# A change to a kernel

A Trainium2 kernel in raw Bass. Each change is traced through the code before it is run; then its result is given, and at the end why.

## The inputs

From the reference program:

~~~python
D_MODEL = 1024
BATCH = 1
SEQ = 512
DEPTH = 2
N_MIXERS = 4
HEAD_DIM = 64
ROPE_THETA = 10000.0
NORM_EPS = 1e-6
PLE_DIM = 256
Q_BLOCK = 128
NEG_INF = -1e30
DIFF_HEADS = D_MODEL // (2 * HEAD_DIM)
DIFF_VDIM = 2 * HEAD_DIM
DIFF_IN = 4 * DIFF_HEADS * HEAD_DIM + DIFF_HEADS * DIFF_VDIM
DIFF_OUT = DIFF_HEADS * DIFF_VDIM
DIFF_LAMBDA_STD = 0.1
NSA_HEADS = D_MODEL // HEAD_DIM
NSA_GROUPS = 4
NSA_CMP_LEN = 32
NSA_CMP_STRIDE = 16
NSA_CMP_HIDDEN = 128
NSA_SLC_BLOCK = 64
NSA_TOPN = 16
NSA_N_LOCAL = 2
NSA_WINDOW = 512
NSA_Q_CHUNK = 16
NSA_FORCE_BONUS = 1e4
NSA_IN = NSA_HEADS * HEAD_DIM + 6 * NSA_GROUPS * HEAD_DIM + 3 * NSA_HEADS
NSA_OUT = NSA_HEADS * HEAD_DIM
MOBA_HEADS = D_MODEL // HEAD_DIM
MOBA_BLOCK = 256
MOBA_TOPK = 3
MOBA_Q_CHUNK = 8
MOBA_IN = 3 * MOBA_HEADS * HEAD_DIM
MOBA_OUT = MOBA_HEADS * HEAD_DIM
DIL_PATTERNS = ((128, 1), (512, 4), (2048, 16))
DIL_HEADS = 8
DIL_Q_BLOCK = 64
DIL_IN = len(DIL_PATTERNS) * 3 * DIL_HEADS * HEAD_DIM
~~~

The reference program's inputs, by name, type and shape:

~~~text
x: float32 [1, 512, 1024]
p: float32 [2, 1, 512, 256]
positions: int32 [1, 512]
norm_gains: float32 [2, 4, 1024]
ple_norm_g: float32 [2, 1024]
ple_gate_w: float32 [2, 1024, 1024]
ple_proj_w: float32 [2, 256, 1024]
ffn_w_up: float32 [2, 1024, 5632]
ffn_conv_w: float32 [2, 3, 5632]
ffn_conv_b: float32 [2, 5632]
ffn_w_down: float32 [2, 2816, 1024]
diff_w_in: float32 [1, 1024, 3072]
diff_w_out: float32 [1, 1024, 1024]
diff_lam_q1: float32 [1, 64]
diff_lam_k1: float32 [1, 64]
diff_lam_q2: float32 [1, 64]
diff_lam_k2: float32 [1, 64]
diff_subln_g: float32 [1, 128]
nsa_w_in: float32 [1, 1024, 2608]
nsa_w_out: float32 [1, 1024, 1024]
nsa_ck_pos: float32 [1, 32, 64]
nsa_ck_w1: float32 [1, 32, 64, 128]
nsa_ck_w2: float32 [1, 128, 64]
nsa_cv_pos: float32 [1, 32, 64]
nsa_cv_w1: float32 [1, 32, 64, 128]
nsa_cv_w2: float32 [1, 128, 64]
moba_w_in: float32 [0, 1024, 3072]
moba_w_out: float32 [0, 1024, 1024]
dil_w_in: float32 [0, 1024, 4608]
dil_w_out: float32 [0, 512, 1024]
~~~

## The kernel

This version passes the check below. Parts that the changes do not touch are left out, as marked.

~~~python
from contextlib import ExitStack, contextmanager
import math
import numpy as np
import concourse.bass as bass
import concourse.mybir as mybir
F32 = mybir.dt.float32
F32R = mybir.dt.float32r
BF16 = mybir.dt.bfloat16
I32 = mybir.dt.int32
ALU = mybir.AluOpType
ACT = mybir.ActivationFunctionType
AX = mybir.AxisListType
P = 128
SEQ = 512
D = 1024
TT = SEQ // P
KT = D // P
HEAD = 64
HALF = D // 2
LAYERS = 2
# ... lines 21 to 39 left out
RAW = 4
PARTS = 4
PLAN, _at = {}, 0
for _name, _n in (("v", 8), ("qk", 2 * DIFF_HEADS), ("out0", 8), ("up0", 2 * FT), ("down0", FT),
# ... lines 44 to 46 left out
    PLAN[_name] = _at
# ... lines 48 to 51 left out
GAINS = 5
# ... lines 53 to 60 left out
        self.engine, self.sem, self.base, self.n = engine, sem, 0, 0
# ... lines 62 to 71 left out
        before = self.base + self.n
# ... lines 73 to 77 left out
def trunk(nc, x_in, w_in, const_in, gain_in, conv_in, subln_in, lam_in, pos_in, pT_in, w1_in,
          cpos_in, w2_in, out):
    ctx = ExitStack()
    with ctx:
# ... lines 82 to 84 left out
        nT_hi = sb("nT_hi", [P, KT, SEQ], F32R)
        nT_lo = sb("nT_lo", [P, KT, SEQ], F32R)
        w_raw = [sb(f"w_raw{i}", [P, D]) for i in range(RAW)]
# ... lines 88 to 92 left out
        g_post = sb("g_post", [P, D])
# ... lines 94 to 104 left out
        neg_lam = sb("neg_lam", [P, 1])
        lam = sb("lam", [P, 4])
        y0 = sb("y0", [P, TT, HALF])
        nm = sb("nm", [P, TT, 2])
        sums = sb("sums", [P, 2, TT, 2])
        st1 = sb("st1", [P, 4])
        osum = sb("osum", [P, 3, TT])
        coef = sb("coef", [P, 2, TT])
        st2 = sb("st2", [P, 2, TT, 2])
        cst = sb("cst", [P, 3, TT * GHEADS])
        def overlay(*parts):
            with ExitStack() as on:
                return [sb(*part, on=on) for part in parts]
        const, pos_i, ang, turn, xn0, red, lam_v, lam_p = overlay(
            ("const", [P, C_ALL], F32), ("pos_i", [P, SEQ], I32), ("ang", [P, SEQ], F32),
            ("turn", [P, SEQ], F32), ("xn0", [P, TT, D], F32), ("red", [P, SEQ], F32), ("lam_v", [P, 4, HEAD], F32), ("lam_p", [P, 2, HEAD], F32))
        (V, oT0_hi, oT0_lo, qT0, qT1, kT0, kT1, sh, t1, pr, amix, pT, o_raw, o_nrm, o_sq) = overlay(
            ("V", [P, TT, D], F32), ("oT0_hi", [P, KT, SEQ], F32R), ("oT0_lo", [P, KT, SEQ], F32R),
            ("qT0", [P, SEQ], F32), ("qT1", [P, SEQ], F32), ("kT0", [P, SEQ], F32), ("kT1", [P, SEQ], F32),
            ("sh", [P, SEQ], F32), ("t1", [P, SEQ], F32),
            ("pr", [P, 2, SEQ], F32), ("amix", [P, 2, SEQ], F32), ("pT", [P, 2, SEQ], F32),
            ("o_raw", [P, TT, P], F32), ("o_nrm", [P, TT, P], F32), ("o_sq", [P, TT, P], F32))
        qT, kT = [qT0, qT1], [kT0, kT1]
        hT_hi, hT_lo = overlay(("hT_hi", [P, FT, SEQ], F32R), ("hT_lo", [P, FT, SEQ], F32R))
        room = ("xn", [P, D], F32)
        xn, pe_raw, pe_hi, pe_lo, sg = overlay(
            room, ("pe_raw", [P, 2, SEQ], F32), ("pe_hi", [P, 2, SEQ], F32R), ("pe_lo", [P, 2, SEQ], F32R),
            ("sg", [P, TT, HALF], F32))
        keep1 = [("oT1_hi", [P, KT, SEQ], F32R), ("oT1_lo", [P, KT, SEQ], F32R),
                 ("kcmp", [P, GROUPS, N_PAD], F32), ("kc", [P, GROUPS, 2, N_PAD], F32R), ("Vblk", [P, GROUPS, GHEADS * HEAD], F32),
                 ("gates", [P, TT, 3 * D // HEAD], F32)]
        (_, oT1_hi, oT1_lo, kcmp, kc, Vblk, gates, w1k, w1v, KR, VR, hid_k, hid_v, w2, cbias, gT, ksh, kt1) = overlay(
            ("room_cmp", *room[1:]), *keep1, ("w1k", [P, CMP_LEN // 2, CMP_HIDDEN], F32), ("w1v", [P, CMP_LEN // 2, CMP_HIDDEN], F32),
            ("KR", [P, CMP_STRIDE // 2, GROUPS + 1, N_PAD], F32), ("VR", [P, CMP_STRIDE // 2, GROUPS + 1, N_PAD], F32),
            ("hid_k", [P, GROUPS, N_PAD], F32), ("hid_v", [P, GROUPS, N_PAD], F32),
            ("w2", [P, 2, HEAD], F32), ("cbias", [P, 2], F32), ("gT", [P, SEQ], F32),
            ("ksh", [HEAD, SEQ], F32), ("kt1", [HEAD, SEQ], F32))
        (_, _, _, _, _, _, _, cm, Vg, vT, Kh, Kl, Q0, Q1, Q2, Q3, gp, gpT, sc, pc, pcT,
         og) = overlay(
            ("room_group", *room[1:]), *[("again_" + n, s, d) for n, s, d in keep1],
            ("cm", [P, 2, TT * N_PAD], F32),
            ("Vg", [P, TT, P + HEAD], F32), ("vT", [P, SEQ], F32),
            ("Kh", [P, 2, SEQ], F32R), ("Kl", [P, 2, SEQ], F32R),
            ("Q0", [P, SEQ], F32R), ("Q1", [P, SEQ], F32R), ("Q2", [P, SEQ], F32R), ("Q3", [P, SEQ], F32R),
            ("gp", [P, 2, 2, SEQ], F32), ("gpT", [P, 2, 2, SEQ], F32),
            ("sc", [P, TT, GHEADS, N_PAD], F32), ("pc", [P, TT, GHEADS, N_PAD], F32),
            ("pcT", [P, TT, P], F32),
            ("og", [P, TT, P], F32))
        Q = [Q0, Q1, Q2, Q3]
        gsh, gt1 = xn[:, 0:SEQ], xn[:, SEQ:2 * SEQ]
        opair = y0
        oc = y0[:, 2:4, :].rearrange("p a n -> p (a n)").rearrange("p (t h n) -> p t h n", t=TT, h=GHEADS)
        banks_a = ctx.enter_context(nc.psum_tensor("banks_a", [P, 4, 512], F32))
        banks_b = ctx.enter_context(nc.psum_tensor("banks_b", [P, 4, 512], F32))
        A, B = [banks_a[:, n, :] for n in range(4)], [banks_b[:, n, :] for n in range(4)]
        names = """
        x_in0 x_in1 x_in2 x_in3 consts_in gain_in gpost_in conv_in lamv_in pos_in sub_in
        w_in0 w_in1 w_in2 w_in3 w_hi_done w_lo_done units_done tile_done
        consts_ready rope_in rope_tab lam_sum lam_exp lam_ready
        std_done xn_done xT_done nhi_done nlo_done x_updated
        ysq_done y0_done ystd_done xfirst_done v_done
        qrope_done krope_done scores_done negmax_done probs_done mix_done mixT_done ovar_done orinv_done pT_done pv_done
        oraw_done onrm_done oT_done oThi_done oTlo_done
        aff_done gateconv_done conv_done gelu_done h_done hhi_done hlo_done
        ple_in pehi_done pelo_done sig_done xhalf_done
        cmpw_in kr_done shifted_done gsig_done gatesT_done hid_done gelc_done kv_done kvc_done kchi_done kclo_done pad_ready cm_in
        groupkv_done ghi_done glo_done gkx_done vT_done vTt_done vg_done
        csc_done cexp_in cexp_done cp_done cpT_done cpTc_done coc_done oc_done
        gscores_done gnegmax_done gprobs_done gT_done gpTa_done gpTv_done gpv_done
        oread_done opair_done goT_done goThi_done goTlo_done
        out_done chain_act chain_dve chain_pool
        """.split()
        S = {n: ctx.enter_context(nc.semaphore(n)) for n in names}
        block = ctx.enter_context(nc.Block())
        def tok(t):
            return slice(t * P, (t + 1) * P)
        def side(m):
            return slice(m * HEAD, (m + 1) * HEAD)
        def by_token(cols, odd):
            return cols.rearrange("p (n j o) -> p o j n", j=CMP_STRIDE // 2, o=2)[:, odd, :, :]
        def xT_banks(q, t):
            if q == 0:
                return ((A[0], A[1]), (A[2], A[3]), (B[0], B[1]), (B[2], B[3]))[t]
            return (B[2], B[3]) if t == TT - 1 else (B[0], B[1])
        def normed(q, t):
# ... lines 190 to 199 stand in the diff
                    sp.dma_start(w_raw[r][:, :], w_in[bass.ds(i * RAW + r, 1), :, :].rearrange("a p n -> (a p) n"))\
                        .then_inc(S[f"w_in{r}"], 16)
            for u in range(UNITS // RAW * RAW, UNITS):
                sp.wait_ge(S["w_lo_done"], PARTS * (u + 1 - RAW))
                sp.dma_start(w_raw[u % RAW][:, :], w_in[u, :, :]).then_inc(S[f"w_in{u % RAW}"], 16)
            for t in range(TT):
                sp.wait_ge(S["x_updated"], 4 * (3 * LAYERS - 1) + t + 1)
                sp.dma_start(out[:, t, :], x[:, t, :]).then_inc(S["out_done"], 16)
            sp.wait_ge(S["out_done"], 16 * TT)
        @block.gpsimd
        def _(pool):
            chain = Chain(pool, S["chain_pool"])
            link = chain.link
            for n, c in enumerate((-0.5, 1.5)):
                link(pool.memset(coef[:, n, :], c))
            def low(k, slot, u1):
                pool.wait_ge(S["w_hi_done"], u1)
                for part in range(PARTS):
                    cols = slice(part * D // PARTS, (part + 1) * D // PARTS)
                    pool.tensor_tensor(w_lo[slot][:, cols], w_raw[k % RAW][:, cols], w_hi[slot][:, cols].bitcast(F32),
                                       ALU.subtract).then_inc(S["w_lo_done"], 1)
            def lows(start, end):
                whole = (end - start) // RING
                with pool.Fori(0, whole) as i:
                    for k in range(RING):
                        low(start + k, (start + k) % RING, start + i * RING + (k + 1))
                for u in range(start + whole * RING, end):
                    low(u, u % RING, u + 1)
            def o_normed(h):
                pool.wait_ge(S["ovar_done"], h + 1)
                v, e, y = osum[:, 0, :], osum[:, 1, :], osum[:, 2, :]
                link(pool.tensor_tensor(v, v, coef[:, 0, :], ALU.mult))
                for n in range(NEWTON):
                    link(pool.tensor_tensor(e, y, y, ALU.mult))
                    link(pool.tensor_tensor(e, e, v, ALU.mult))
                    link(pool.tensor_tensor(e, e, coef[:, 1, :], ALU.add))
                    last = pool.tensor_tensor(y, y, e, ALU.mult)
                    if n < NEWTON - 1:
                        link(last)
                last.then_inc(S["orinv_done"], 1)
                pool.wait_ge(S["orinv_done"], h + 1)
                pool.wait_ge(S["oraw_done"], h + 1)
                pool.tensor_tensor(o_nrm[:, :, :], o_raw[:, :, :], y.unsqueeze(2).broadcast_to([P, TT, P]),
                                   ALU.mult).then_inc(S["onrm_done"], 1)
            ahead = PLAN["qk"] + RING + 4
            lows(0, ahead)
            with chain.loop(0, (DIFF_HEADS - 2) // 2, 2 * (4 * NEWTON)) as i:
                for p in range(2):
                    u = ahead + 2 * p
                    low(u, u % RING, u + 4 * i + 1)
                    o_normed(2 * i + p)
                    low(u + 1, (u + 1) % RING, u + 4 * i + 2)
            o_normed(DIFF_HEADS - 2)
            o_normed(DIFF_HEADS - 1)
            lows(ahead + 2 * (DIFF_HEADS - 2), UNITS)
        @block.scalar
        def _(act):
            chain = Chain(act, S["chain_act"])
            link = chain.link
            def signal(ins, name, value):
                ins.then_inc(S[name], 1)
                act.wait_ge(S[name], value)
            def w_high(u, i=0, per=0):
                if u >= UNITS:
                    return
                if u >= RING:
                    act.wait_ge(S["units_done"], u + 1 - RING + per * i)
                act.wait_ge(S[f"w_in{u % RAW}"], 16 * (u // RAW + 1) + 16 * (per // RAW) * i)
                act.activation(w_hi[u % RING][:, :], w_raw[u % RAW][:, :], ACT.Copy).then_inc(S["w_hi_done"], 1)
            def square(src, accum, spare):
                return act.activation(spare, src, ACT.Square, scale=D ** -0.5, accum_out=accum)
            def root(q, t):
                signal(act.activation(std[:, t:t + 1], ss[:, 1, t:t + 1], ACT.Sqrt, bias=ss[:, 0, t:t + 1]), "std_done",
                       4 * q + t + 1)
            def root_table():
                act.activation(std[:, TT:TT + 1], eps[:, :], ACT.Sqrt)
            def first_stats(t):
                link(square(x[:, t, 0:HALF], ss[:, 2, t:t + 1], y0[:, t, :]))
                link(act.activation(ss[:, 0, t:t + 1], ss[:, 2, t:t + 1], ACT.Identity, bias=eps[:, :]))
# ... lines 279 to 286 left out
            def nT_high(q, t):
                for b, bank in enumerate(xT_banks(q, t)):
                    act.wait_ge(S["xT_done"], 8 * q + 2 * t + b + 1)
                    signal(act.activation(nT_hi[:, 4 * b:4 * b + 4, tok(t)],
                                          bank.rearrange("p (k n) -> p k n", k=4), ACT.Copy),
                           "nhi_done", 8 * q + 2 * t + b + 1)
            def gains(q, r):
                if q:
                    act.wait_ge(S["nlo_done"], 8 * q)
                act.dma_start(g_pre[:, :], gain_in[GAINS * (q // 3) + 2 * (q % 3), :, :]).then_inc(S["gain_in"], 16)
                if r is not None:
                    act.dma_start(g_post[:, :], gain_in[GAINS * (r // 2) + 1 + 2 * (r % 2), :, :])\
                        .then_inc(S["gpost_in"], 16)
            def output_norm(r, phase, name, n, q, asked=0):
                U = PLAN[name]
                for k in range(asked, n // 2):
                    w_high(U + k + RING)
                act.wait_ge(S["units_done"], U + n // 2)
                for t in range(TT):
                    signal(square(B[t], yss[:, 0, t:t + 1], y0[:, t, :]), "ysq_done", 4 * r + t + 1)
                    link(act.activation(yst[:, 0, t:t + 1], yss[:, 0, t:t + 1], ACT.Identity, bias=eps[:, :]))
                root_table()
                for k in range(n // 2, n - 4):
                    w_high(U + k + RING)
                def y_stats(t):
                    if t < TT - 1:
                        act.wait_ge(S["tile_done"], 3 * phase + t + 1)
                    else:
                        act.wait_ge(S["units_done"], U + n)
# ... lines 316 to 327 left out
                y_stats(2)
                w_high(U + n)
                nT_high(q, 1)
                x_stats(2)
                w_high(U + n + 1)
                y_stats(3)
                w_high(U + n + 2)
                x_stats(3)
                nT_high(q, 2)
                w_high(U + n + 3)
                nT_high(q, 3)
            def mlp(layer, name):
                U = PLAN[name]
                def pair(i, p, peeled):
                    j = 2 * i + p
                    if not peeled:
                        act.wait_ge(S["hlo_done"], FT * layer + j - 1)
                    def affine(v, dst, bank):
                        act.wait_ge(S["units_done"], U + 2 * j + v + 1)
                        f = j + v * FT
                        signal(act.activation(dst, bank[:, :], ACT.Identity, bias=conv[:, bass.ds(4 * f + 3, 1)],
                                              scale=conv[:, bass.ds(4 * f + 2, 1)]),
                               "aff_done", 2 * FT * layer + 2 * j + v + 1)
                    affine(0, y0[:, p, :], A[2 * p])
                    w_high(U + RING + 2 * p, i, RING)
                    affine(1, y0[:, 2 + p, :], A[2 * p + 1])
                    act.wait_ge(S["gateconv_done"], FT * layer + j + 1)
                    signal(act.activation(y0[:, p, :], y0[:, p, :], ACT.Gelu_apprx_tanh), "gelu_done",
                           FT * layer + j + 1)
                    w_high(U + RING + 2 * p + 1, i, RING)
                    act.wait_ge(S["h_done"], FT * layer + j + 1)
                    signal(act.activation(hT_hi[:, bass.ds(j, 1), :].rearrange("p a n -> p (a n)"),
                                          y0[:, 2 + p, :], ACT.Copy), "hhi_done", FT * layer + j + 1)
                for p in range(2):
                    pair(0, p, True)
                with chain.loop(1, FT // 2, 0) as i:
                    for p in range(2):
                        pair(i, p, False)
            def embed(layer, q, phase):
                Ua, Up, Ub = (PLAN[f"gate{layer}a"], PLAN[f"ple{layer}"], PLAN[f"gate{layer}b"])
                act.wait_ge(S["units_done"], Ua)
                act.dma_start(pe_raw[:, :, :], pT_in[layer, :, :, :]).then_inc(S["ple_in"], 16)
                act.wait_ge(S["ple_in"], 16 * (layer + 1))
                signal(act.activation(pe_hi[:, :, :], pe_raw[:, :, :], ACT.Copy), "pehi_done", layer + 1)
                w_high(Ua + RING)
                w_high(Ua + 1 + RING)
                w_high(Ua + 2 + RING)
                def sigmoid(half, t, bank):
                    signal(act.activation(sg[:, t, :], bank[t][:, :], ACT.Sigmoid), "sig_done",
                           8 * layer + 4 * half + t + 1)
                act.wait_ge(S["units_done"], Ua + 4)
                for t in range(TT):
                    sigmoid(0, t, A)
                w_high(Ua + 3 + RING)
                for k in range(2):
                    w_high(Up + k + RING)
                def second(t):
                    if t < TT - 1:
                        act.wait_ge(S["tile_done"], 3 * phase + t + 1)
                    else:
                        act.wait_ge(S["units_done"], Ub + 4)
                    act.wait_ge(S["xhalf_done"], 4 * layer + t + 1)
                    sigmoid(1, t, B)
                if layer == LAYERS - 1:
                    for t in range(TT):
                        second(t)
                    return
                for t in range(TT):
                    act.wait_ge(S["xhalf_done"], 4 * layer + t + 1)
                    first_stats(t)
                second(0)
                stats(q, 0)
                for t in range(1, TT):
                    second(t)
                    if t >= 2:
                        w_high(Ub + 2 * t)
                    nT_high(q, t - 1)
                    if t == 2:
                        w_high(Ub + 5)
# ... lines 407 to 429 stand in the diff
            act.dma_start(conv[:, :], conv_in[0, :, :]).then_inc(S["conv_in"], 16)
            UV = PLAN["v"] + RING
            w_high(UV)
            w_high(UV + 1)
            act.wait_ge(S["rope_in"], 1)
            signal(act.activation(sinT[:, :], red[:, :], ACT.Sin, scale=const[:, C_SIGN:C_SIGN + 1]), "rope_tab", 1)
            act.wait_ge(S["rope_in"], 2)
            signal(act.activation(cosT[:, :], turn[:, :], ACT.Sin), "rope_tab", 2)
            w_high(UV + 2)
            w_high(UV + 3)
            act.wait_ge(S["lam_sum"], 1)
            signal(act.activation(lam[:, 2:4], lam[:, 0:2], ACT.Exp), "lam_exp", 1)
            for u in range(4, 8):
                w_high(UV + u)
            def exps(h, p, qt):
                for c in range(2):
                    act.wait_ge(S["negmax_done"], 4 * h + qt + 1)
                    if not (isinstance(h, int) and h == 0 and qt < 2):
                        act.wait_ge(S["mix_done"], 4 * h + qt - 1)
                    n = (qt + 1) * P
                    scores = B[2 * (qt % 2) + c][:, 0:n]
                    signal(act.activation((scores, pr[:, qt % 2, 0:n])[c], scores, ACT.Exp,
                                          bias=nm[:, qt, c:c + 1],
                                          accum_out=sums[:, p, qt, c:c + 1]),
                           "probs_done", 8 * h + 2 * qt + c + 1)
            def p_turned(h, qt):
                act.wait_ge(S["mixT_done"], 4 * h + qt + 1)
                if not (isinstance(h, int) and h == 0 and qt < 2):
                    act.wait_ge(S["pv_done"], 4 * h + qt - 1)
                n = (qt + 1) * P
                signal(act.activation(pT[:, qt % 2, 0:n], A[2][:, 0:n], ACT.Copy), "pT_done", 4 * h + qt + 1)
            def o_out(h):
                act.wait_ge(S["pv_done"], 4 * h + 4)
                if not (isinstance(h, int) and h == 0):
                    act.wait_ge(S["onrm_done"], h)
                link(act.activation(o_sq[:, :, :], A[3].rearrange("p (t n) -> p t n", t=TT), ACT.Square))
                signal(act.activation(o_raw[:, :, :], A[3].rearrange("p (t n) -> p t n", t=TT), ACT.Copy),
                       "oraw_done", h + 1)
            def oT_high(h):
                act.wait_ge(S["oT_done"], h + 1)
                signal(act.activation(oT0_hi[:, bass.ds(h, 1), :].rearrange("p a n -> p (a n)"), A[2][:, :],
                                      ACT.Identity, scale=subg[:, :]), "oThi_done", h + 1)
            def head(h, p, first=False, keys=True, queries=True, i=0, per=0, u=0):
                exps(h, p, 0)
                exps(h, p, 1)
                if not first:
                    o_out(h - 1)
                p_turned(h, 0)
                exps(h, p, 2)
                p_turned(h, 1)
                exps(h, p, 3)
                p_turned(h, 2)
                if keys:
                    w_high(u, i, per)
                if not first:
                    oT_high(h - 1)
                p_turned(h, 3)
                if queries:
                    w_high(u + 1, i, per)
            UH = PLAN["qk"] + RING
            for u in range(3):
                w_high(UH + u)
            act.wait_ge(S["lam_ready"], 1)
            head(0, 0, first=True, u=UH + 3)
            with chain.loop(0, (DIFF_HEADS - 4) // 2, 2) as i:
                for p in range(2):
                    head(2 * i + (p + 1), (p + 1) % 2, i=i, per=4, u=UH + 5 + 2 * p)
            for h in range(DIFF_HEADS - 3, DIFF_HEADS):
                head(h, h % 2, keys=h < DIFF_HEADS - 1, queries=h < DIFF_HEADS - 2, u=UH + 3 + 2 * h)
            o_out(DIFF_HEADS - 1)
            w_high(PLAN["out0"] + RING)
            oT_high(DIFF_HEADS - 1)
            gains(1, None)
            output_norm(0, 0, "out0", 8, 1, asked=1)
            gains(2, 1)
            mlp(0, "up0")
            output_norm(1, 1, "down0", FT, 2)
            gains(3, 2)
            act.dma_start(conv[:, :], conv_in[1, :, :]).then_inc(S["conv_in"], 16)
# ... lines 509 to 512 left out
            gains(4, None)
            for g in range(GROUPS):
                w_high(PLAN["cmp"] + RING + g)
# ... lines 516 to 518 left out
            w_high(PLAN["cmp"] + RING + GROUPS)
            act.wait_ge(S["units_done"], PLAN["branch"] + 1)
            signal(act.activation(gT[:, :], B[2], ACT.Sigmoid), "gsig_done", 1)
# ... lines 522 to 545 left out
            def group(g, first, i=0, u=0, per=0):
                def step(h, k):
                    return 16 * g + 4 * h + k
                def gexps(h, k):
                    qt = ORDER[k]
                    n = (qt + 1) * P
                    for c in range(2):
# ... lines 553 to 555 left out
                        signal(act.activation(gp[:, k % 2, c, 0:n], B[2 * (k % 2) + c][:, 0:n], ACT.Exp,
# ... lines 557 to 566 left out
                def query_high(n):
                    act.wait_ge(S["groupkv_done"], 3 * g + 1 + n)
                    for m in range(2):
                        signal(act.activation(Q[2 * n + m][side(m), :], B[n][side(m), :], ACT.Copy), "ghi_done",
                               8 * g + 2 * n + m + 1)
                w_high(u, i, per)
# ... lines 573 to 576 left out
                w_high(u + 1, i, per)
                query_high(1)
                w_high(u + 2, i, per)
                act.wait_ge(S["groupkv_done"], 3 * g + 3)
                for c in range(2):
                    signal(act.activation(Kh[side(c), c, :], B[2][side(c), :], ACT.Copy), "ghi_done", 8 * g + 4 + c + 1)
# ... lines 583 to 593 left out
                act.wait_ge(S["units_done"], PLAN["group"] + 4 * g + 4)
# ... lines 595 to 603 left out
                for n, (h, k) in enumerate(seq):
# ... lines 605 to 607 left out
                    if n == 1:
                        w_high(u + 3, i, per)
            UG = PLAN["group"] + RING
# ... lines 611 to 613 left out
            w_high(PLAN["out1"] + RING)
# ... lines 615 to 617 left out
            gains(5, 3)
# ... lines 619 to 622 left out
        def _(dve):
# ... lines 624 to 628 left out
            def prepare(q, t):
                if t == 0:
                    dve.wait_ge(S["gain_in"], 16 * (q + 1))
# ... lines 632 to 639 left out
            def nT_low(q, t):
                for b, bank in enumerate(xT_banks(q, t)):
                    dve.wait_ge(S["nhi_done"], 8 * q + 2 * t + b + 1)
                    signal(dve.tensor_tensor(nT_lo[:, 4 * b:4 * b + 4, tok(t)],
                                             bank.rearrange("p (k n) -> p k n", k=4),
                                             nT_hi[:, 4 * b:4 * b + 4, tok(t)].bitcast(F32), ALU.subtract),
                           "nlo_done", 8 * q + 2 * t + b + 1)
            def output_norm(r, phase, name, n, q):
                U = PLAN[name]
                dve.wait_ge(S["gpost_in"], 16 * (r + 1))
                for t in range(TT):
                    dve.wait_ge(S["ysq_done"], 4 * r + t + 1)
                    signal(dve.tensor_tensor(y0[:, t, :], B[t], g_post[:, 0:HALF], ALU.mult), "y0_done", 4 * r + t + 1)
                def update(t):
# ... lines 654 to 658 left out
                    link(dve.scalar_tensor_tensor(A[t], A[t], scale, g_post[:, HALF:D], ALU.mult, ALU.mult))
# ... lines 660 to 703 left out
            def embed(layer, q, phase):
                Up = PLAN[f"ple{layer}"]
# ... lines 706 to 708 left out
                dve.wait_ge(S["units_done"], Up + 1)
                for t in range(TT):
                    dve.wait_ge(S["sig_done"], 8 * layer + t + 1)
                    link(dve.tensor_tensor(sg[:, t, :], sg[:, t, :], B[t][:, :], ALU.mult))
                    signal(dve.tensor_tensor(x[:, t, 0:HALF], x[:, t, 0:HALF], sg[:, t, :], ALU.add), "xhalf_done",
                           4 * layer + t + 1)
                dve.wait_ge(S["units_done"], Up + 2)
# ... lines 716 to 760 left out
            for half in range(2):
                dve.wait_ge(S["units_done"], PLAN["v"] + 4 * (half + 1))
                for t in range(TT):
                    signal(dve.tensor_copy(V[:, t, half * HALF:(half + 1) * HALF], (A, B)[half][t][:, :]), "v_done",
# ... lines 765 to 770 left out
            def mix(h, p, qt):
# ... lines 772 to 779 left out
                signal(dve.scalar_tensor_tensor(amix[:, qt % 2, 0:n], pr[:, qt % 2, 0:n], st1[:, 2:3],
                                                B[2 * (qt % 2)][:, 0:n], ALU.mult, ALU.add),
# ... lines 782 to 798 left out
            def head_rope(h, p, k):
                dve.wait_ge(S["units_done"], PLAN["qk"] + 2 * h + k + 1)
# ... lines 801 to 834 left out
            for g in range(GROUPS):
                dve.wait_ge(S["units_done"], PLAN["cmp"] + g + 1)
# ... lines 837 to 854 left out
            def group(g, first):
                def step(h, k):
                    return 16 * g + 4 * h + k
                U = PLAN["group"]
# ... lines 859 to 885 left out
                for n in range(3):
                    dve.wait_ge(S["units_done"], U + 4 * g + (n + 1))
                    rope_in_bank(B[n], B[n], "groupkv_done", 3 * g + n + 1, (gt1, gsh), (SCALE, SCALE, 1.0)[n])
# ... lines 889 to 891 left out
                    if n < 2:
                        for m in range(2):
                            dve.wait_ge(S["ghi_done"], 8 * g + 2 * n + m + 1)
                            signal(dve.tensor_tensor(Q[2 * n + m][side(1 - m), :], B[n][side(m), :],
# ... lines 896 to 903 left out
                for c in range(2):
                    dve.wait_ge(S["ghi_done"], 8 * g + 4 + c + 1)
                    dve.tensor_tensor(Kl[side(c), c, :], B[2][side(c), :], Kh[side(c), c, :].bitcast(F32),
# ... lines 907 to 964 left out
        def _(pe):
            def weights(u):
                pe.wait_ge(S["w_lo_done"], u * PARTS)
            def transpose(dst, src):
                return pe.matmul(dst, src, ident[:, :], start=True, stop=True, is_transpose=True)
            def transposes(q, t):
                if q and t < TT - 1:
                    pe.wait_ge(S["nlo_done"], 8 * q + 2 * t)
                for b, bank in enumerate(xT_banks(q, t)):
                    pe.wait_ge(S["xn_done"], 8 * q + 2 * t + b + 1)
                    for k in range(4):
                        m = transpose(bank[:, k * P:(k + 1) * P], normed(q, t)[:, (4 * b + k) * P:(4 * b + k + 1) * P])
                    m.then_inc(S["xT_done"], 1)
            def features(bank, slot, rhs_hi, rhs_lo, part=None, cols=slice(0, SEQ), passes=None):
                steps = [(k, pas) for k in range(KT) for pas in range(3)]
                if part is not None:
                    steps = steps[8 * part:8 * part + 8]
                if passes is not None:
                    steps = [(k, pas) for pas in passes for k in range(KT)]
                for k, pas in steps:
                    w = (w_hi, w_hi, w_lo)[pas][slot]
                    r = (rhs_hi, rhs_lo, rhs_hi)[pas]
                    m = pe.matmul(bank[:, cols], w[:, k * P:(k + 1) * P], r[:, k, cols], start=(k, pas) == (0, 0),
                                  stop=(k, pas) == (KT - 1, 2))
# ... lines 989 to 996 left out
            def by_unit(U, units, banks, lhs_hi, lhs_lo, n_k, before=None):
                for n in units:
                    weights(U + n + 1)
                    if before:
                        before(n)
                    of_tiles(U, n, range(TT), banks, lhs_hi, lhs_lo, n_k).then_inc(S["units_done"], 1)
            def of_tiles(U, n, tiles, banks, lhs_hi, lhs_lo, n_k, passes=range(3)):
                for c in range(2):
                    kk = 2 * n + c - (n_k if 2 * n >= n_k else 0)
                    for t in tiles:
                        m = tokens(banks[t], (U + n) % RING, c, lhs_hi, lhs_lo, kk, t, n_k, passes)
                return m
            def by_tile(U, units, banks, lhs_hi, lhs_lo, n_k, within, at, free=None):
                for t in range(TT):
                    if free:
                        free(t)
                    for n in units:
                        if t == 0:
                            weights(U + n + 1)
                        if n == units[at]:
                            within(t)
                        m = of_tiles(U, n, (t,), banks, lhs_hi, lhs_lo, n_k)
                        if t == TT - 1:
                            m.then_inc(S["units_done"], 1)
                    if t < TT - 1:
                        m.then_inc(S["tile_done"], 1)
            def cross(U, q, part):
                def first_tiles(n):
                    pe.wait_ge(S["w_hi_done"], U + n + 1)
                    part(n, 0, (0,))
                    if n == 0:
                        pe.wait_ge(S["nlo_done"], 8 * q + 4)
                    part(n, 0, (1,))
                    weights(U + n + 1)
                    part(n, 0, (2,))
                pe.wait_ge(S["nhi_done"], 8 * q + 4)
                first_tiles(0)
                transposes(q, 2)
                first_tiles(1)
                transposes(q, 3)
                first_tiles(2)
                pe.wait_ge(S["nlo_done"], 8 * q + 8)
                for n in range(3):
                    part(n, 1, (0, 1, 2)).then_inc(S["units_done"], 1)
            def feature_part(U):
                return lambda n, m, passes: features(A[n], (U + n) % RING, nT_hi, nT_lo,
                                                     cols=slice(256 * m, 256 * m + 256), passes=passes)
            def feature_start(U, q):
                cross(U, q, feature_part(U))
                weights(U + 4)
                features(A[3], (U + 3) % RING, nT_hi, nT_lo).then_inc(S["units_done"], 1)
            def output(U, n, q, lhs_hi, lhs_lo, n_k, r, before=None):
                by_unit(U, range(n // 2), B, lhs_hi, lhs_lo, n_k, before)
                by_unit(U, range(n // 2, n - 4), A, lhs_hi, lhs_lo, n_k)
                def within(t):
                    if t >= 2:
                        if t == 2:
                            pe.wait_ge(S["y0_done"], 4 * r + 4)
                        transposes(q, t - 2)
                by_tile(U, range(n - 4, n), A, lhs_hi, lhs_lo, n_k, within, 1)
            def mlp(layer, name, q):
                U = PLAN[name]
                feature_start(U, q)
                with pe.Fori(1, FT // 2) as i:
                    for p in range(2):
                        pe.wait_ge(S["conv_done"], FT * layer + 2 * i + (p - 1))
                        for v in range(2):
                            weights(U + (2 * p + v + 1) + 4 * i)
                            features(A[2 * p + v], (U + 2 * p + v) % RING, nT_hi, nT_lo).then_inc(S["units_done"], 1)
            def down(layer, name, q, r):
                def hidden(n):
                    pe.wait_ge(S["hlo_done"], FT * layer + min(2 * n + 2, FT))
                output(PLAN[name], FT, q, hT_hi, hT_lo, FT, r, hidden)
            def embed(layer, q, after_q):
                Ua, Up, Ub = PLAN[f"gate{layer}a"], PLAN[f"ple{layer}"], PLAN[f"gate{layer}b"]
                cross(Ua, after_q, lambda n, m, passes: of_tiles(Ua, n, (2 * m, 2 * m + 1), A, nT_hi, nT_lo, KT,
                                                       sorted((0, 2, 1)[pas] for pas in passes)))
                by_unit(Ua, (3,), A, nT_hi, nT_lo, KT)
                pe.wait_ge(S["pelo_done"], layer + 1)
                for half, banks in enumerate((B, A)):
                    weights(Up + half + 1)
                    for t in range(TT):
                        if half:
                            pe.wait_ge(S["sig_done"], 8 * layer + t + 1)
                        for c in range(2):
                            m = tokens(banks[t], (Up + half) % RING, c, pe_hi, pe_lo, c, t, 2)
                    m.then_inc(S["units_done"], 1)
                def free(t):
                    pe.wait_ge(S["xhalf_done"], 4 * layer + t + 1)
                def within(t):
                    if q is not None and t >= 2:
                        if t == 2:
                            pe.wait_ge(S["sig_done"], 8 * layer + 6)
# ... lines 1090 to 1106 stand in the diff
                k = part // 3
                if part % 3 == 0:
                    pe.wait_ge(S["w_lo_done"], h * (2 * PARTS) + PARTS * (PLAN["qk"] + k + 1))
                    if not (isinstance(h, int) and h == 0):
                        pe.wait_ge(S[("qrope_done", "krope_done")[k]], h)
                m = features(A[k], (PLAN["qk"] + 2 * p + k) % RING, nT_hi, nT_lo, part % 3)
                if part % 3 == 2:
                    m.then_inc(S["units_done"], 1)
            def scores(h, p, qt):
                n = (qt + 1) * P
                if not (isinstance(h, int) and h == 0 and qt < 2):
                    pe.wait_ge(S["mix_done"], 4 * h + qt - 1)
                for c in range(2):
                    rows = slice(HEAD * c, HEAD * c + HEAD)
                    pe.matmul(B[2 * (qt % 2) + c][:, 0:n], qT[p][rows, tok(qt)], kT[p][rows, 0:n], start=True,
                              stop=False)
                for c in range(2):
                    pe.matmul(B[2 * (qt % 2) + c][:, n - P:n], ident_b[:, :], causal_b[:, :], start=False,
                              stop=True).then_inc(S["scores_done"], 1)
            def turn_mix(h, qt):
                pe.wait_ge(S["mix_done"], 4 * h + qt + 1)
                if not (isinstance(h, int) and h == 0 and qt == 0):
                    pe.wait_ge(S["pT_done"], 4 * h + qt)
                for kb in range(qt + 1):
                    m = transpose(A[2][:, kb * P:(kb + 1) * P], amix[:, qt % 2, kb * P:(kb + 1) * P])
                m.then_inc(S["mixT_done"], 1)
            def values(h, qt):
                pe.wait_ge(S["pT_done"], 4 * h + qt + 1)
                if qt == 0 and not (isinstance(h, int) and h == 0):
                    pe.wait_ge(S["oraw_done"], h)
                for kb in range(qt + 1):
                    m = pe.matmul(A[3][:, tok(qt)], pT[:, qt % 2, kb * P:(kb + 1) * P],
                                  V[:, kb, bass.ds(h * P, P)], start=kb == 0, stop=kb == qt)
                m.then_inc(S["pv_done"], 1)
            def turn_o(h):
                pe.wait_ge(S["onrm_done"], h + 1)
                for t in range(TT):
                    m = transpose(A[2][:, tok(t)], o_nrm[:, t, :])
                m.then_inc(S["oT_done"], 1)
            def head(h, p, first=False, keys=True, queries=True):
                def next_keys(*parts):
                    if keys:
                        for part in parts:
                            project(h + 1, 3 + part, 1 - p)
                def later_queries(*parts):
                    if queries:
                        for part in parts:
                            project(h + 2, part, p)
                pe.wait_ge(S["qrope_done"], h + 1)
                pe.wait_ge(S["krope_done"], h + 1)
                scores(h, p, 0)
                scores(h, p, 1)
                next_keys(0, 1)
                turn_mix(h, 0)
                scores(h, p, 2)
                values(h, 0)
                turn_mix(h, 1)
                scores(h, p, 3)
                next_keys(2)
                values(h, 1)
                turn_mix(h, 2)
                later_queries(0)
                if not first:
                    pe.wait_ge(S["pT_done"], 4 * h + 3)
                    turn_o(h - 1)
                later_queries(1, 2)
                if not first:
                    pe.wait_ge(S["oTlo_done"], h)
                turn_mix(h, 3)
                values(h, 2)
                values(h, 3)
            pe.wait_ge(S["v_done"], 4)
            for part in range(6):
                project(0, part, 0)
            for part in range(3):
                project(1, part, 1)
            pe.wait_ge(S["v_done"], 8)
            head(0, 0, first=True)
            with pe.Fori(0, (DIFF_HEADS - 4) // 2) as i:
# ... lines 1186 to 1194 left out
            output(PLAN["out0"], 8, 1, oT0_hi, oT0_lo, KT, 0, last_head)
# ... lines 1196 to 1198 left out
            feature_start(PLAN["cmp"], 3)
            U = PLAN["branch"]
            weights(U + 1)
            features(B[2], U % RING, nT_hi, nT_lo).then_inc(S["units_done"], 1)
# ... lines 1203 to 1229 left out
            def group(g, first):
# ... lines 1231 to 1265 left out
                def gscores(h, k):
# ... lines 1267 to 1273 left out
                    for c in range(2):
                        for K in (Kh, Kl):
                            pe.matmul(B[2 * (k % 2) + c][:, 0:n], Q[h][:, tok(qt)], K[:, c, 0:n],
                                      start=K is Kh, stop=False)
                    for c in range(2):
                        pe.matmul(B[2 * (k % 2) + c][:, n - P:n], ident_b[:, :], causal_b[:, :], start=False,
# ... lines 1280 to 1302 left out
                U = PLAN["group"]
                seq = [(h, k) for h in range(GHEADS) for k in range(TT)]
                for n in range(3):
                    weights(4 * g + (U + n + 1))
                    features(B[n], (U + n) % RING, nT_hi, nT_lo).then_inc(S["units_done"], 1)
# ... lines 1308 to 1315 left out
                weights(4 * g + (U + 4))
                if not first:
                    pe.wait_ge(S["goTlo_done"], 2 * g)
                for part in range(2):
                    features(A[2], (U + 3) % RING, nT_hi, nT_lo, part)
                gscores(*seq[0])
                features(A[2], (U + 3) % RING, nT_hi, nT_lo, 2).then_inc(S["units_done"], 1)
# ... lines 1323 to 1345 left out
            output(PLAN["out1"], 8, 4, oT1_hi, oT1_lo, KT, 2, last_pairs)
# ... lines 1347 to 1400 left out
def kernel(**inputs):
# ... lines 1402 to 1405 left out
    gains = np.concatenate([i["norm_gains"], i["ple_norm_g"][:, None]], 1).reshape(LAYERS * GAINS, 1, D)
    taps = np.concatenate([i["ffn_conv_w"], i["ffn_conv_b"][:, None]], 1)
    arrays = {
# ... lines 1409 to 1411 left out
        "gains": np.broadcast_to(gains, (LAYERS * GAINS, P, D)),
# ... lines 1413 to 1434 left out
~~~

## The check

Each version is built for the chip and then run in the instruction-level simulator with its race detector on. The run must end, and the outputs must be finite and agree with the reference within bounds. A version can fail by a data race, a semaphore race, a deadlock, NaN or inf, wrong values, a read of memory that it has not written, or a refusal by the build. The simulator fills memory that was never written with NaN and refuses most reads of bytes that still belong to an earlier tile. The race detector takes semaphore waits and drains, with what follows from them, as order. Queue order serves between TensorE's matmuls and transposes, except in the row-tile case below; on another engine it does not order a compute instruction's write after an earlier compute instruction's read, whatever the distance. It also counts as data races, when nothing orders them, two engines on one PSUM bank and 32-partition quadrant, reads included; two matmuls from different row tiles of one tiling mode into one bank and quadrant; and two Pool instructions in which different Q7 cores both read or both write the same 16 partitions, the cores being counted from each operand's start partition. A wait on an engine's compute instruction covers its earlier compute instructions. Most reads of SBUF or PSUM bytes last written under another tensor's name are refused, padding included.

## Change 1, to the kernel above

~~~diff
--- before.py
+++ after.py
@@ -190,10 +190,18 @@
             return xn0[:, t, :] if q == 0 else xn[:, :]
         @block.sync
         def _(sp):
-            for t in range(TT):
+            def rows(t):
                 sp.dma_start(x[:, t, :], x_in[:, t, :]).then_inc(S[f"x_in{t}"], 16)
-                if t < RAW:
-                    sp.dma_start(w_raw[t][:, :], w_in[t, :, :]).then_inc(S[f"w_in{t}"], 16)
+            def raw(u):
+                sp.dma_start(w_raw[u][:, :], w_in[u, :, :]).then_inc(S[f"w_in{u}"], 16)
+            rows(0)
+            rows(1)
+            raw(0)
+            rows(2)
+            raw(1)
+            rows(3)
+            for u in range(2, RAW):
+                raw(u)
             with sp.Fori(1, UNITS // RAW) as i:
                 for r in range(RAW):
                     sp.wait_ge(S["w_lo_done"], i * (PARTS * RAW) + PARTS * (r + 1 - RAW))
@@ -407,23 +415,24 @@
                     stats(q, t)
                 nT_high(q, TT - 1)
                 w_high(Ub + 7)
+            gains(0, None)
             act.dma_start(const[:, :], const_in).then_inc(S["consts_in"], 16)
-            gains(0, 0)
             act.wait_ge(S["consts_ready"], 2)
             root_table()
             input_stats(0)
-            w_high(0)
             input_stats(1)
             nT_high(0, 0)
-            w_high(1)
+            w_high(0)
             input_stats(2)
             nT_high(0, 1)
+            w_high(1)
             input_stats(3)
             nT_high(0, 2)
+            w_high(2)
             nT_high(0, 3)
-            w_high(2)
             w_high(3)
             act.wait_ge(S["consts_ready"], 5)
+            act.dma_start(g_post[:, :], gain_in[1, :, :]).then_inc(S["gpost_in"], 16)
             act.dma_start(pos_i[:, :], pos_in).then_inc(S["pos_in"], 16)
             act.dma_start(lam_v[:, :, :], lam_in).then_inc(S["lamv_in"], 16)
             act.dma_start(subg[:, :], subln_in).then_inc(S["sub_in"], 16)
@@ -1090,17 +1099,27 @@
                         transposes(q, t - 2)
                 by_tile(Ub - 4, range(4, 8), B, nT_hi, nT_lo, KT, within, 2, free)
             pe.wait_ge(S["consts_ready"], 5)
-            for t in range(TT + 1):
-                if t < TT:
-                    transposes(0, t)
-                if t:
-                    pe.wait_ge(S["nlo_done"], 2 * t)
-                    if t == 1:
-                        weights(PLAN["v"] + 2)
-                    for n in range(2):
-                        m = of_tiles(PLAN["v"], n, (t - 1,), A, nT_hi, nT_lo, KT)
-                        if t == TT:
-                            m.then_inc(S["units_done"], 1)
+            def first_tile(n):
+                pe.wait_ge(S["w_hi_done"], PLAN["v"] + n + 1)
+                of_tiles(PLAN["v"], n, (0,), A, nT_hi, nT_lo, KT, (0,))
+                if n == 0:
+                    pe.wait_ge(S["nlo_done"], 2)
+                of_tiles(PLAN["v"], n, (0,), A, nT_hi, nT_lo, KT, (2,))
+                weights(PLAN["v"] + n + 1)
+                of_tiles(PLAN["v"], n, (0,), A, nT_hi, nT_lo, KT, (1,))
+            transposes(0, 0)
+            transposes(0, 1)
+            pe.wait_ge(S["nhi_done"], 2)
+            first_tile(0)
+            first_tile(1)
+            for t in range(1, TT):
+                if t < TT - 1:
+                    transposes(0, t + 1)
+                pe.wait_ge(S["nlo_done"], 2 * t + 2)
+                for n in range(2):
+                    m = of_tiles(PLAN["v"], n, (t,), A, nT_hi, nT_lo, KT)
+                    if t == TT - 1:
+                        m.then_inc(S["units_done"], 1)
             by_unit(PLAN["v"], range(2, 4), A, nT_hi, nT_lo, KT)
             by_unit(PLAN["v"], range(4, 8), B, nT_hi, nT_lo, KT)
             def project(h, part, p):
~~~

### Trace

1. The hunks in order.
   - Sync queue: the first loads become rows(0), rows(1), raw(0), rows(2), raw(1), rows(3), raw(2), raw(3). It touches `x`, `w_raw[0..3]`, `x_in0..3` and `w_in0..3`.
   - Scalar queue: `gains(0, None)` now precedes the `const` load. `w_high(0)` moves after `nT_high(0, 0)`, `w_high(1)` after `nT_high(0, 1)`, and `w_high(2)` between `nT_high(0, 2)` and `nT_high(0, 3)`. `g_post` loads after `consts_ready` reaches 5, on `gpost_in`.
   - Tensor queue: the loop for units v0 and v1 is rewritten. `first_tile` runs three passes over bank A[0], with waits on `nhi_done`, `w_hi_done`, `nlo_done` and `w_lo_done`. Tiles 1 to 3 follow.

2. Sync loads. Does each semaphore still get one increment of 16 from one DMA before the Fori? Four `rows` calls hit `x_in0` to `x_in3`, and `raw` with u = 0, 1, 2, 3 hits `w_in0` to `w_in3`. The slots are the old ones, nothing is loaded twice, and the Fori still starts at unit 4. Completion order between DMAs is not relied on, because each has its own semaphore.

3. Gains. `gains(0, None)` with q = 0 loads `gain_in[0]` and adds 16 to `gain_in`; `prepare(0, 0)` waits for 16. The late DMA reads `gain_in[1, :, :]`, and the old formula gives GAINS*0 + 1 + 0 = 1. `gpost_in` gets its first 16 there, and `output_norm` with r = 0 waits for 16. The next writer, `gains(2, 1)`, is far later in the same scalar queue, after `output_norm(0, ...)`. The printed uses of `g_post` stand behind `gpost_in`, so this part closes.

4. Could the scalar order deadlock against the new PE order?
   - PE runs transposes(0,0), transposes(0,1), then waits `nhi_done` 2, given by `nT_high(0, 0)`, which needs only `xT_done` 2.
   - `first_tile(0)` waits `w_hi_done` 1; `w_high(0)` follows that call directly. Then `nlo_done` 2 from DVE, then `w_lo_done` 4 from Pool, which needs `w_hi_done` 1.
   - `first_tile(1)` waits `w_hi_done` 2; `w_high(1)` follows `nT_high(0, 1)`, which needs `xT_done` 4, already issued by PE. `weights(2)` needs `w_lo_done` 8.
   - For t = 1 PE issues transposes(0,2), which feeds `nT_high(0, 2)`. For t = 2 it issues transposes(0,3), which feeds `nT_high(0, 3)`.
   
   `w_high(2)` and `w_high(3)` are needed only by later units. No cycle appears in the printed lines.

5. The pass numbers. `tokens` is left out. The passing `embed` maps the feature passes (0, 1, 2) to (0, 2, 1), where feature pass 1 is `w_hi` with `rhs_lo` and pass 2 is `w_lo` with `rhs_hi`. So token pass 2 should be `nT_lo` with `w_hi`, and pass 1 should be `nT_hi` with `w_lo`. `first_tile` runs 0 behind `w_hi_done`, 2 behind `nlo_done` 2, and 1 behind `weights(n + 1)`. For n = 0 these are unit 0, slot 0, kk = 0 and 1; for n = 1, slot 1, kk = 2 and 3. The operands match the waits. `embed` already splits one accumulation in this way, although the start condition itself is unseen.

6. PSUM banks, tile 0. `xT_banks(0, 0)` is (A[0], A[1]); t = 1 gives (A[2], A[3]), t = 2 gives (B[0], B[1]), t = 3 gives (B[2], B[3]). Tile t of the value projection writes A[t]. Thus `of_tiles(PLAN["v"], 0, (0,), A, ...)` overwrites A[0], which holds the transposed features of tile 0. Who still reads A[0]?
   - ACT: `nT_high(0, 0)` copies A[0] and A[1] into `nT_hi` and raises `nhi_done` to 1 and 2.
   - DVE: `nT_low(0, 0)` waits `nhi_done` 1, then computes `bank - nT_hi` with `bank` = A[0], raising `nlo_done` to 1; then A[1], raising it to 2.

   The old code had `pe.wait_ge(S["nlo_done"], 2 * t)` at t = 1, so 2, before the first `of_tiles` into A[0]. The new order is `pe.wait_ge(S["nhi_done"], 2)`, then `pe.wait_ge(S["w_hi_done"], 1)`, then the pass 0 matmuls into A[0]. Only after them comes `if n == 0: pe.wait_ge(S["nlo_done"], 2)`.

7. Does another wait cover DVE's read of A[0]? `nhi_done` and `w_hi_done` are both raised by ACT. `w_high(0)` waits only on `w_in0`, since u = 0 skips the `units_done` wait. The remaining candidate is `xn_done`: transposes(0,1) waits for 3 and 4. If DVE raised these in `prepare(0, 1)` after running `nT_low(0, 0)`, the read would be covered.
   - The DVE call order for q = 0 is in omitted lines and cannot be read.
   - `normed(0, t)` returns `xn0[:, t, :]`, a separate row block per tile, so preparation can run ahead.
   - ACT runs `input_stats(1)` before `nT_high(0, 0)`, which lets tile 1 be prepared before the low half of tile 0.
   
   The matching DVE order is prepare 0, prepare 1, low 0. Under it, `xn_done` 4 precedes the read of A[0] and covers nothing.

8. Could the `cross` precedent excuse this early start? There, for q ≥ 1, transposes use B banks while the early passes write A[0..2]. For the pass 0 matmuls, `nhi_done` then guards only the `nT_hi` operand. Here output and transposed source share A[0], so the same wait is too weak. PE's write and DVE's read meet on A[0], every quadrant. The Trainium skill's PSUM page says such a meeting is not arbitrated and raises a collision error, even for different addresses in one bank. Overwritten values would also spoil `nT_lo`, but the race detector sees the missing order first.

9. The remaining tiles. t = 1 writes A[1] after `nlo_done` 4, which covers its reads at 2. t = 2 writes A[2] after 6, and t = 3 writes A[3] after 8. transposes(0,2) and (0,3) go to B. Units v0 and v1 each raise `units_done` once at t = 3, so the count is 2 as before. `first_tile(1)` writes A[0] only after `nlo_done` 2 has passed. These close.

10. Weighing. Loads, gains, semaphore counts and wait cycles hold. The fault is `first_tile(0)` pass 0 writing A[0] behind ACT's `nhi_done` alone, while DVE's `nT_low(0, 0)` subtracts from that bank. The reservation is the omitted DVE order. The forecast is a data race on PSUM bank A[0] at the start of the value projection.

Verdict before the run: it fails with a data race (chance of passing: 9 in 100).

### Result

The version failed with a data race.

~~~text
PsumBankConflict: PSUM bank conflict (core 0): PE WRITE(banks_a) and the earlier DVE READ(banks_a) both use PSUM bank 0, partitions 0-31, and nothing orders them: the earlier instruction is DVE instruction #12 and engine PE is only synchronized with DVE instructions through #11.
Prior Instruction I-2969 : DVE TensorTensor wait:S[nhi_done]>=1 out=[dt.float32r@nT_lo_set:[[4096, 128], [512, 4], [1, 128]]] in=[dt.float32@banks_a_set:[[2048, 128], [1, 512]], dt.float32@nT_hi_set:[[4096, 128], [512, 4], [1, 128]]] op=AluOpType.subtract  update:S[nlo_done]++1
Current Instruction I-5402 :  PE Matmult wait:S[w_hi_done]>=1 out=[dt.float32@banks_a_set:[[2048, 128], [1, 512]]] in=[dt.float32r@w_hi0_set:[[1024, 128], [1, 512]], dt.float32r@nT_hi_set:[[4096, 128], [1, 128]]] start_tensor_calc=True stop_tensor_calc=False tile_size=(128, 128) tile_position=(0, 0) 
~~~

## Trying a fix

Steps 6 and 7 found this: DVE #12, waiting `nhi_done` 1, reads A[0] for `nT_low(0, 0)`; the Matmult waiting `w_hi_done` 1 writes bank 0, knowing DVE only through #11. Pass 0 needs `nlo_done` 1, which ends exactly A[0]'s last read; 2 would also await A[1]'s.

~~~diff
--- before.py
+++ after.py
@@ -1111,4 +1111,5 @@
             transposes(0, 1)
             pe.wait_ge(S["nhi_done"], 2)
+            pe.wait_ge(S["nlo_done"], 1)
             first_tile(0)
             first_tile(1)
~~~

The first increment of `nlo_done` comes from the subtraction that reads A[0], so every matmul of `first_tile` now follows that read; ACT's read is covered by `nhi_done` 2. The other tiles already wait for their banks. The new wait needs only transposes already issued, so it should close no cycle, and no count changes. Left are the unseen start condition in `tokens` and any fault hidden behind the first. Chance of passing: 91 in 100.

The patched version passed the check.

The run confirms that with the `nlo_done` 1 wait the check passes; the patched version was not run on a chip. The patch cures the fault, giving up only the overlap of pass 0 with DVE's subtraction from A[0]. "A[0]'s last read" holds for tile 0's features: `dve.tensor_copy(V[...` reads A[0] later. That the new wait closes no cycle rests also on DVE's order, which is partly in left-out lines; `nhi_done` 2 has already been awaited at that point.

## Why change 1 failed

The deciding rule, from the Trainium skill's PSUM page and the message, is that two engines on one bank and quadrant need an order. Before the change, the wait for `nlo_done` 2 ahead of the first `of_tiles` gave it. The page says the chip raises an error and colliding reads mostly return wrong data; overwritten features would also spoil `nT_lo`. A chip would be exposed too whenever the two overlap (not run).

The trace in hindsight. The forecast of the trace was right. Step 6 decided it by pairing `pe.wait_ge(S["nhi_done"], 2)` with DVE's later read of A[0]; step 7 checked that `w_hi_done` adds no DVE order. Recounted: the old loop waited for `nlo_done` 2 at t = 1, and the failing one waits for 4, 6 and 8 for tiles 1 to 3, as step 9 has it. Step 7 rested on left-out DVE lines and inferred that `xn_done` 4 precedes the low half; the message bears out what matters there, since the order that PE has with DVE stops just short of the read. Step 5 rested on the unseen `tokens`; the patched version, with the same pass order, supports it.

To carry over. When matmuls are moved ahead of a wait, list every other engine that may still read or write the destination bank in the same quadrants: a wait that makes the operand ready, here `nhi_done`, does not free a bank that another engine still uses.
